# A change to a kernel

A Trainium2 kernel in Tile for eight cores. Each change is traced through the code before it is run; then its result is given, and at the end why.

## The inputs

From the reference program:

~~~python
D_MODEL = 1024
BATCH = 1
SEQ = 512
DEPTH = 1
CHUNK = 64
EPS = 1e-6
LRU_WIDTH = D_MODEL
LRU_HEADS = 8
LRU_HEAD_DIM = LRU_WIDTH // LRU_HEADS
LRU_CONV = 4
LRU_C = 8.0
CONV_WIDTH = D_MODEL
CONV_GROUPS = 8
CONV_K = 3
N_BRANCHES = 2
IN_COLS = 2 * LRU_WIDTH + 3 * CONV_WIDTH + N_BRANCHES * D_MODEL
PEER_HEADS = 8
PEER_NKEYS = 128
PEER_N = PEER_NKEYS * PEER_NKEYS
PEER_DKEY = 256
PEER_HALF = PEER_DKEY // 2
PEER_TOPK = 16
PEER_BLOCK = 128
kernel_name = "hybrid_rglru_shortconv_peer"
_drawn_inputs = setup_float32
def setup_float32(seed: int = 0) -> dict:
    key = jax.random.key(0)
    ks = jax.random.split(key, 20)
    f = jnp.float32
    L = DEPTH
    def nrm(k, shape, scale):
        return jax.random.normal(k, shape, f) * scale
    x = nrm(ks[0], (BATCH, SEQ, D_MODEL), 1.0)
    norm1_g = 1.0 + nrm(ks[1], (L, D_MODEL), 0.02)
    w_in = nrm(ks[2], (L, D_MODEL, IN_COLS), D_MODEL ** -0.5)
    conv_a_w = nrm(ks[3], (L, LRU_CONV, LRU_WIDTH), LRU_CONV ** -0.5)
    conv_a_b = nrm(ks[4], (L, LRU_WIDTH), 0.01)
    w_a = nrm(ks[5], (L, LRU_HEADS, LRU_HEAD_DIM, LRU_HEAD_DIM), LRU_HEAD_DIM ** -0.5)
    b_a = nrm(ks[6], (L, LRU_WIDTH), 0.01)
    w_x = nrm(ks[7], (L, LRU_HEADS, LRU_HEAD_DIM, LRU_HEAD_DIM), LRU_HEAD_DIM ** -0.5)
    b_x = nrm(ks[8], (L, LRU_WIDTH), 0.01)
    a_init = jax.random.uniform(ks[9], (L, LRU_WIDTH), f, 0.9, 0.999)
    sig = a_init ** (1.0 / LRU_C)
    lru_lambda = jnp.log(sig) - jnp.log1p(-sig)
    conv_b_w = nrm(ks[10], (L, CONV_K, CONV_WIDTH), CONV_K ** -0.5)
    w_out = nrm(ks[11], (L, D_MODEL, D_MODEL), D_MODEL ** -0.5)
    norm2_g = 1.0 + nrm(ks[12], (L, D_MODEL), 0.02)
    peer_wq = nrm(ks[13], (L, D_MODEL, PEER_HEADS * PEER_DKEY), D_MODEL ** -0.5)
    peer_subkeys = nrm(ks[14], (L, PEER_HEADS, 2, PEER_NKEYS, PEER_HALF), PEER_HALF ** -0.5)
    peer_u = nrm(ks[15], (L, PEER_N, D_MODEL), D_MODEL ** -0.5)
    peer_v = nrm(ks[16], (L, PEER_N, D_MODEL), PEER_HEADS ** -0.5)
    final_g = 1.0 + nrm(ks[17], (D_MODEL,), 0.02)
    return {"x": x, "norm1_g": norm1_g, "w_in": w_in, "conv_a_w": conv_a_w, "conv_a_b": conv_a_b,
            "w_a": w_a, "b_a": b_a, "w_x": w_x, "b_x": b_x, "lru_lambda": lru_lambda,
            "conv_b_w": conv_b_w, "w_out": w_out, "norm2_g": norm2_g, "peer_wq": peer_wq,
            "peer_subkeys": peer_subkeys, "peer_u": peer_u, "peer_v": peer_v, "final_g": final_g}
def setup_float32(seed=0):
    import zlib
    import numpy as np
    out = dict(_drawn_inputs(seed))
    spreads = {}
    factors = {'b_a': 51.297, 'b_x': 38.198, 'final_g': 8.238}
    for name, (base, spread) in spreads.items():
        noise = np.random.default_rng([zlib.crc32(name.encode()), seed]).standard_normal(out[name].shape)
        drawn = base * np.exp(spread * noise) if base else spread * noise
        out[name] = __import__('jax').numpy.asarray(drawn.astype(out[name].dtype))
    for name, factor in factors.items():
        out[name] = (out[name] * factor).astype(out[name].dtype)
    return out
def setup_inputs():
    return {k: jnp.asarray(v).astype(jnp.bfloat16) for k, v in setup_float32(0).items()}
~~~

## The kernel

This version passes the check below.

~~~python
from concourse import mybir
import concourse.bass as bass
from concourse.masks import make_identity
BF = mybir.dt.bfloat16
F32 = mybir.dt.float32
U32 = mybir.dt.uint32
A = mybir.AluOpType
AF = mybir.ActivationFunctionType
AX = mybir.AxisListType
GROUPS = [list(range(8))]
EPS = 1e-6
def input_shard_spec():
    a = ("core_a", "core_b", "hbm")
    return {
        "conv_a_w": (None, None, a),
        "conv_a_b": (None, a),
        "w_a": (None, a, None, None),
        "b_a": (None, a),
        "w_x": (None, a, None, None),
        "b_x": (None, a),
        "lru_lambda": (None, a),
        "conv_b_w": (None, None, a),
        "peer_wq": (None, None, a),
        "peer_subkeys": (None, a, None, None, None),
        "peer_u": (None, a, None),
        "peer_v": (None, a, None),
    }
def kernel(tc, ins, outs):
    nc = tc.nc
    pid = nc.sync.partition_id()
    out = outs[0][0]
    E = mybir.EngineType
    with tc.sbuf_pool(name="sb", bufs=1) as sb, tc.psum_pool(name="ps", bufs=1) as ps:
        mgr = [sb.tile([128, 8, 32], BF, name=f"mgr{h}") for h in range(2)]
        xall = [sb.tile([128, 8, 8, 32], BF, name=f"xall{h}") for h in range(2)]
        pk = [sb.tile([128, 96], BF, name=f"pk{h}") for h in range(2)]
        gt = [sb.tile([128, 8, 256], BF, name=f"gt{m}") for m in range(4)]
        orx = [sb.tile([64, 8, 256], BF, name=f"orx{m}") for m in range(3)]
        orl = [sb.tile([128, n], BF, name=f"orl{d}") for d, n in enumerate((512, 384, 128))]
        fin = [sb.tile([128, 1024], BF, name=f"fin{m}") for m in range(3)]
        fil = [sb.tile([128, 512], BF, name=f"fil{d}") for d in range(2)]
        shared = [t[:] for t in mgr + xall + pk + gt + orx + orl + fin + fil]
        with tc.collective(replica_groups=GROUPS, shared_outs=shared, sems=21) as cc:
            sems = list(cc.sems)
            def send(dst, src, **how):
                sem = sems.pop(0)
                inc = cc.remote_dma_broadcast_einops(dst, src, remote_sem=sem, **how)
                cc.wait_inc(sem, inc, acquire=[dst])
            K = dict(tc=tc, nc=nc, ins=ins, out=out, sb=sb, ps=ps, pid=pid, send=send, mgr=mgr,
                     xall=xall, pk=pk, gt=gt, orx=orx, orl=orl, fin=fin, fil=fil)
            with tc.manual_schedule(engines={E.PE, E.DVE, E.Activation, E.SP, E.Pool}):
                with tc.sbuf_pool(name="arena", bufs=1) as arena:
                    body(arena=arena, **K)
def rstd(nc, r, ms, nhalf, eps=EPS):
    nc.gpsimd.tensor_scalar(out=r, in0=ms, scalar1=eps, scalar2=None, op0=A.add)
    nc.gpsimd.tensor_tensor(out=r, in0=r, in1=nhalf[0 : r.shape[0], 0:1], op=A.pow)
class At:
    def __init__(self, arena, offset):
        self.arena, self.offset = arena, offset
    def tile(self, shape, dtype, name, bufs=1):
        n = {BF: 2, F32: 4, U32: 4}[dtype]
        for s in shape[1:]:
            n *= s
        n = (n + 31) // 32 * 32
        if not hasattr(self, "seen"):
            self.seen = {}
        if name not in self.seen:
            self.seen[name] = self.offset
            self.offset += n * bufs
        return self.arena.tile(shape, dtype, name=name, bufs=bufs, offset=self.seen[name])
def body(*, tc, nc, ins, out, sb, arena, ps, pid, send, mgr, xall, pk, gt, orx, orl, fin, fil):
    V, S, T, P = nc.vector, nc.scalar, nc.tensor, nc.gpsimd
    ld = nc.sync.dma_start
    a_x, a_w, a_v, ea = At(arena, 0), At(arena, 16384), At(arena, 30720), At(arena, 63488)
    def mm_tile(name="mm", bufs=4):
        return ps.tile([128, 512], F32, name=name, bufs=bufs)
    def tp_tile():
        return ps.tile([128, 8, 128], BF, name="tp", bufs=2)
    lam = ea.tile([1, 128], BF, name="lam")
    nc.scalar.dma_start(out=lam[:], in_=ins["lru_lambda"][:, :])
    a_g = At(arena, 47104)
    g1 = a_g.tile([128, 1024], BF, name="g1")
    nc.scalar.dma_start(out=g1[:], in_=ins["norm1_g"][0:1, :].broadcast_to([128, 1024]))
    rows = ea.tile([10, 128], BF, name="rows")
    nhalf = sb.tile([128, 1], F32, name="nhalf")
    P.memset(nhalf[:], -0.5)
    P.dma_start(out=rows[0:4], in_=ins["conv_a_w"][0])
    P.dma_start(out=rows[7:10], in_=ins["conv_b_w"][0])
    x = a_x.tile([128, 4, 1024], BF, name="x")
    xsrc = ins["x"][0].rearrange("(m p) d -> m p d", p=128)
    win = a_w.tile([128, 8, 7, 128], BF, name="win")
    wsrc = ins["w_in"][0].rearrange("(k p) (s c) -> s p k c", p=128, s=7)
    def ld_x(m):
        ld(out=x[:, m], in_=xsrc[m])
    def ld_w(s):
        ld(out=win[:, :, s], in_=wsrc[s][:, :, bass.ds(pid * 128, 128)])
    ld_x(0)
    ld_x(1)
    ld_w(0)
    ld_w(1)
    ld(out=rows[4:5], in_=ins["conv_a_b"][:, :])
    ld(out=rows[5:6], in_=ins["b_a"][:, :])
    ld(out=rows[6:7], in_=ins["b_x"][:, :])
    ld_x(2)
    wa = ea.tile([128, 2, 128], BF, name="wa")
    ld(out=wa[:, 0], in_=ins["w_a"][0, 0])
    ld(out=wa[:, 1], in_=ins["w_x"][0, 0])
    ld_x(3)
    for s in (4, 2, 3, 5, 6):
        ld_w(s)
    xo = ea.tile([64, 1024], BF, name="xo")
    for m in range(4):
        ld(out=xo[m * 16 : m * 16 + 16], in_=ins["x"][0][bass.ds(pid * 16 + m * 128, 16), :])
    g2T = sb.tile([128, 4, 2], BF, name="g2T")
    g2src = ins["norm2_g"][0].rearrange("(b k j r) -> b j k r", b=4, k=4, r=2)
    for b in range(4):
        nc.gpsimd.dma_start(out=g2T[b * 32 : b * 32 + 32], in_=g2src[b])
    wop = a_v.tile([128, 8, 4, 128, 2], BF, name="wop")
    wo_src = ins["w_out"][0].rearrange("(k p) d -> p k d", p=128)
    a_wo = At(arena, 0), At(arena, 55296)
    wout = []
    for q in range(4):
        wout.append(a_wo[q // 2].tile([128, 2, 1024], BF, name=f"wout{q // 2}", bufs=2))
        ld(out=wout[q][:], in_=wo_src[:, 2 * q : 2 * q + 2])
    usrc = ins["peer_u"][0].rearrange("(n i) (b c) -> b i n c", i=32, b=4)
    ur = {}
    def ld_u(e):
        ur[e] = a_v.tile([128, 8, 256], BF, name="ur", bufs=4)
        for b in range(4):
            ld(out=ur[e][b * 32 : b * 32 + 32], in_=usrc[b][:, 8 * e : 8 * e + 8])
    wq = sb.tile([128, 8, 256], BF, name="wq")
    sk = ea.tile([128, 2, 128], BF, name="sk")
    seen = sb.tile([1, 8], BF, name="seen")
    def hold(ap):
        ld(out=seen[:], in_=ap)
    ident = sb.tile([128, 128], BF, name="ident")
    make_identity(nc, ident[:])
    onesb = sb.tile([128, 128], BF, name="onesb")
    V.memset(onesb[:], 1.0)
    onesf = sb.tile([32, 128], F32, name="onesf")
    V.memset(onesf[:], 1.0)
    xap = ea.tile([128, 515], BF, name="xap")
    V.memset(xap[:, 0:3], 0.0)
    cvp = ea.tile([128, 514], BF, name="cvp")
    V.memset(cvp[:, 0:2], 0.0)
    wt = mm_tile("va", 2)
    def warm_up(n):
        for _ in range(n):
            T.matmul(wt[:, 0:128], lhsT=onesb[:], rhs=onesb[:], start=True, stop=True)
    warm_up(18)
    lt = mm_tile()
    T.matmul(lt[:, 0:1], lhsT=lam[:], rhs=onesb[0:1, 0:1], start=True, stop=True)
    sp = ea.tile([128, 1], F32, name="sp")
    S.activation(sp[:], lt[:, 0:1], AF.Softplus, scale=-1.0)
    c4 = ea.tile([128, 1], F32, name="c4")
    V.tensor_scalar(out=c4[:], in0=sp[:], scalar1=-4.0, scalar2=None, op0=A.mult)
    warm_up(28)
    warm = ea.tile([128, 1], F32, name="warm")
    ss = ea.tile([128, 4], F32, name="ss")
    mse = ea.tile([128, 4], F32, name="mse")
    xT = a_x.tile([128, 8, 512], BF, name="xT")
    junk = a_g.tile([128, 1024], BF, name="junk")
    xn, r1 = {}, {}
    def squares(m):
        S.activation(junk[:], x[:, m], AF.Square, scale=1.0 / 32, accum_out=ss[:, m : m + 1])
        r1[m] = mse[:, m : m + 1]
        rstd(nc, r1[m], ss[:, m : m + 1], nhalf)
    def gain(m):
        xn[m] = ea.tile([128, 1024], BF, name="xn", bufs=2)
        V.tensor_tensor(out=xn[m][:], in0=x[:, m], in1=g1[:], op=A.mult)
    def scale(m):
        for d in (0, 512):
            V.tensor_scalar(out=xn[m][:, d : d + 512], in0=xn[m][:, d : d + 512],
                            scalar1=r1[m], scalar2=None, op0=A.mult)
    flipped = {}
    def flip(m, eng):
        tp = flipped[m] = tp_tile()
        for k in range(8):
            T.transpose(tp[:, k], xn[m][:, k * 128 : k * 128 + 128], ident[:])
        if eng is not None:
            flip_out(m, eng)
    def flip_half(m, d, eng):
        dst = xT[:, d : d + 4, m * 128 : m * 128 + 128]
        (V.tensor_copy if eng is V else S.copy)(dst, flipped[m][:, d : d + 4])
    def flip_out(m, eng):
        flip_half(m, 0, eng)
        flip_half(m, 4, eng)
    def proj(s, h, acc):
        for k in range(8):
            T.matmul(acc, lhsT=win[:, k, s], rhs=xT[:, k, h * 256 : h * 256 + 256], start=k == 0,
                     stop=k == 7)
    def f32t(name):
        return ea.tile([128, 256], F32, name=name, bufs=1)
    def bft(name):
        return ea.tile([128, 256], BF, name=name, bufs=1)
    vec = sb.tile([128, 10], F32, name="vec")
    hb = ea.tile([128, 2], F32, name="hb")
    dg = ea.tile([128, 7, 128], BF, name="dg")
    def diag(*cols):
        for q, col in cols:
            V.tensor_scalar(out=dg[:, q], in0=ident[:], scalar1=vec[:, col : col + 1],
                            scalar2=None, op0=A.mult)
    def vectors():
        vt = tp_tile()
        T.transpose(vt[:, 0, 0:10], rows[:], ident[0:10, 0:10])
        V.tensor_copy(vec[:], vt[:, 0, 0:10])
        diag((0, 0), (1, 1), (2, 2), (3, 3))
        P.tensor_scalar(out=hb[:], in0=vec[:, 5:7], scalar1=0.5, scalar2=None, op0=A.mult)
    hh = ea.tile([128, 512], F32, name="hh")
    W = [dict() for _ in range(2)]
    def lru_conv(h):
        w, c = W[h], h * 256
        acc = mm_tile()
        for q in range(4):
            T.matmul(acc[:, 0:256], lhsT=dg[:, q], rhs=xap[:, c + q : c + q + 256], start=q == 0,
                     stop=q == 3)
        w["xc"] = bft(f"xc{h}")
        S.activation(w["xc"][:], acc[:, 0:256], AF.Identity, bias=vec[:, 4:5])
    def lru_gates(h):
        lru_gates_mm(h)
        lru_gates_dve(h)
    def lru_gates_mm(h):
        w = W[h]
        acc = mm_tile()
        for q in range(2):
            T.matmul(acc[:, q * 256 : q * 256 + 256], lhsT=wa[:, q], rhs=w["xc"][:], start=True,
                     stop=True)
        w["tr"], w["ti"] = f32t(f"tr{h}"), f32t(f"ti{h}")
        S.activation(w["tr"][:], acc[:, 0:256], AF.Tanh, scale=0.5, bias=hb[:, 0:1])
        w["tl"], w["al"] = f32t(f"tl{h}"), f32t(f"al{h}")
        S.activation(w["tl"][:], w["tr"][:], AF.Tanh, scale=c4[:], bias=c4[:])
        S.activation(w["al"][:], w["tr"][:], AF.Exp, scale=c4[:], bias=c4[:])
        S.activation(w["ti"][:], acc[:, 256:512], AF.Tanh, scale=0.5, bias=hb[:, 1:2])
    def lru_gates_dve(h):
        w = W[h]
        w["a2"] = f32t(f"a2{h}")
        V.tensor_tensor(out=w["a2"][:], in0=w["al"][:], in1=w["al"][:], op=A.mult)
        V.scalar_tensor_tensor(out=w["a2"][:], in0=w["a2"][:], scalar=1.0, in1=w["tl"][:],
                               op0=A.add, op1=A.mult)
        w["ix"] = f32t(f"ix{h}")
        V.scalar_tensor_tensor(out=w["ix"][:], in0=w["ti"][:], scalar=1.0, in1=w["xc"][:],
                               op0=A.add, op1=A.mult)
    def lru_root(h):
        w = W[h]
        w["sq"] = f32t(f"sq{h}")
        S.activation(w["sq"][:], w["a2"][:], AF.Sqrt, scale=-1.0)
    def lru_scan(h):
        w, c = W[h], h * 256
        V.scalar_tensor_tensor(out=w["ix"][:], in0=w["sq"][:], scalar=0.25, in1=w["ix"][:],
                               op0=A.mult, op1=A.mult)
        V.tensor_tensor_scan(hh[:, c : c + 256], w["al"][:], w["ix"][:],
                             0.0 if h == 0 else hh[:, c - 1 : c], A.mult, A.add)
    pga = ps.tile([128, 512], F32, name="va", bufs=2)
    def gate_in(h):
        w, c = W[h], h * 256
        proj(1, h, pga[:, c : c + 256])
    def gate_poly(h):
        w, c = W[h], h * 256
        w["g3"], w["th"], w["ga"] = f32t(f"g3{h}"), f32t(f"th{h}"), f32t(f"ga{h}")
        V.tensor_copy(w["ga"][:], pga[:, c : c + 256])
        V.tensor_tensor(out=w["g3"][:], in0=w["ga"][:], in1=w["ga"][:], op=A.mult)
        V.tensor_scalar(out=w["g3"][:], in0=w["g3"][:], scalar1=0.044715, scalar2=1.0, op0=A.mult,
                        op1=A.add)
        V.tensor_tensor(out=w["g3"][:], in0=w["g3"][:], in1=w["ga"][:], op=A.mult)
    def gate_tanh(h):
        w = W[h]
        S.activation(w["th"][:], w["g3"][:], AF.Tanh, scale=0.7978845608028654)
    def gate_out(h):
        w = W[h]
        V.scalar_tensor_tensor(out=w["g3"][:], in0=w["th"][:], scalar=1.0, in1=w["ga"][:],
                               op0=A.add, op1=A.mult)
    def xa_in(h):
        acc = mm_tile()
        proj(0, h, acc[:, 0:256])
        S.copy(xap[:, 3 + h * 256 : 259 + h * 256], acc[:, 0:256])
    def cv_in(h):
        cv_in_c(h)
        cv_in_v(h)
    def cv_in_c(h):
        w, c = W[h], h * 256
        acc = mm_tile()
        proj(4, h, acc[:, 0:256])
        w["cb"] = bft(f"cb{h}")
        S.copy(w["cb"][:], acc[:, 0:256])
    def cv_in_v(h):
        w, c = W[h], h * 256
        acc = mm_tile()
        proj(2, h, acc[:, 0:256])
        V.tensor_tensor(out=cvp[:, 2 + c : 258 + c], in0=acc[:, 0:256], in1=w["cb"][:], op=A.mult)
    def cv_conv(h):
        w, c = W[h], h * 256
        w["py"] = mm_tile("va", 2) if h == 0 else mm_tile()
        for q in range(3):
            T.matmul(w["py"][:, 0:256], lhsT=dg[:, 4 + q], rhs=cvp[:, c + q : c + q + 256],
                     start=q == 0, stop=q == 2)
    def cv_out(h):
        w = W[h]
        acc = mm_tile()
        proj(3, h, acc[:, 0:256])
        w["bb"] = bft(f"bb{h}")
        S.copy(w["bb"][:], acc[:, 0:256])
        w["yb"] = f32t(f"yb{h}")
    def cv_mul(h):
        w = W[h]
        V.tensor_tensor(out=w["yb"][:], in0=w["py"][:, 0:256], in1=w["bb"][:], op=A.mult)
    def sig(h, s):
        w = W[h]
        acc = mm_tile()
        proj(s, h, acc[:, 0:256])
        w[s] = f32t(f"sg{s}{h}")
        S.activation(w[s][:], acc[:, 0:256], AF.Tanh, scale=0.5)
    def merge_a(h):
        w = W[h]
        V.scalar_tensor_tensor(out=w["g3"][:], in0=w[5][:], scalar=1.0, in1=w["g3"][:], op0=A.add,
                               op1=A.mult)
    def merge_h(h):
        w, c = W[h], h * 256
        V.tensor_tensor(out=w["g3"][:], in0=w["g3"][:], in1=hh[:, c : c + 256], op=A.mult)
    def merge(h):
        w, c = W[h], h * 256
        V.scalar_tensor_tensor(out=w["yb"][:], in0=w[6][:], scalar=1.0, in1=w["yb"][:], op0=A.add,
                               op1=A.mult)
        mg = ea.tile([128, 8, 32], BF, name="mg", bufs=2)
        V.tensor_tensor(out=mg[:].rearrange("p s (m i) -> p m s i", m=2),
                        in0=w["g3"][:].rearrange("p (m s i) -> p m s i", m=2, s=8),
                        in1=w["yb"][:].rearrange("p (m s i) -> p m s i", m=2, s=8), op=A.add)
        send(mgr[h][:], mg[:], rearrange="R p S f -> S p R f")
        hold(mg[0:1, 0, 0:8])
    uT = sb.tile([128, 4, 16, 128, 2], BF, name="uT")
    def uflip(e):
        src = ur[e // 2][:, e % 2 * 4 : e % 2 * 4 + 4].rearrange("p n c -> p (n c)").bitcast(U32)
        V.transpose(
            out=uT[:, :, e].rearrange("p k n r -> p k (n r)").bitcast(U32).rearrange(
                "p k (n i) -> p k n i", i=32),
            in_=src.rearrange("p (n k j) -> p k n j", n=4, k=4))
    skT = sb.tile([128, 2, 128], BF, name="skT")
    def kflip():
        tp = tp_tile()
        for hf in range(2):
            T.transpose(tp[:, hf], sk[:, hf], ident[:])
        V.tensor_copy(skT[:], tp[:, 0:2])
    xoT = ea.tile([128, 8, 64], BF, name="xoT")
    def oflip():
        tp = tp_tile()
        for k in range(8):
            for b in range(4):
                c = b * 256 + k // 2 * 64 + k % 2
                T.transpose(tp[b * 32 : b * 32 + 32, k, 0:64], xo[:, c : c + 63 : 2],
                            ident[0:64, 0:64])
        S.copy(xoT[:], tp[:, :, 0:64])
    hh2 = [sb.tile([128, 8, 32], BF, name=f"hh2{h}") for h in range(2)]
    g2b = g2T[:].rearrange("p k r -> p (k r)").unsqueeze(2).broadcast_to([128, 8, 32])
    def wo_mm(h):
        w = W[h]
        acc = mm_tile()
        w["wo"] = acc[:, 0:256].rearrange("p (k t) -> p k t", t=32)
        for r in range(8):
            for k in range(8):
                T.matmul(w["wo"][:, k], lhsT=wop[:, r, k // 2, :, k % 2], rhs=mgr[h][:, r],
                         start=(r, k) == (0, 0), stop=r == 7, skip_group_check=True)
    def wo_order(eng, r):
        eng.tensor_copy(wop[:, r].rearrange("p k (b j) r -> p k b (j r)", b=4),
                        wout[r // 2][:, r % 2].rearrange("p (b k c) -> p k b c", b=4, k=4))
    a_ns = At(arena, 0), At(arena, 8192)
    def norm2(h):
        w = W[h]
        hT = a_ns[h].tile([128, 8, 32], F32, name=f"hT{h}")
        V.scalar_tensor_tensor(out=hT[:], in0=w["wo"], scalar=0.5,
                               in1=xoT[:, :, h * 32 : h * 32 + 32], op0=A.mult, op1=A.add)
        hsq = a_ns[h].tile([128, 8, 32], BF, name=f"hsq{h}")
        V.tensor_tensor(out=hsq[:], in0=hT[:], in1=hT[:], op=A.mult)
        hg = a_ns[h].tile([128, 8, 32], F32, name=f"hg{h}")
        V.tensor_tensor(out=hg[:], in0=hT[:], in1=g2b, op=A.mult)
        w["hT"], w["hsq"], w["hg"] = hT, hsq, hg
    def norm2_sum(h, inside):
        w = W[h]
        hT, hsq = w["hT"], w["hsq"]
        sm = mm_tile()
        for k in range(8):
            T.matmul(sm[0:32, 0:1], lhsT=hsq[:, k], rhs=onesb[:, 0:1], start=k == 0, stop=k == 7)
        ms2 = a_ns[h].tile([32, 2], F32, name=f"ms2{h}")
        V.tensor_scalar(out=ms2[:, 0:1], in0=sm[0:32, 0:1], scalar1=1.0 / 1024, scalar2=None,
                        op0=A.mult)
        r2 = ms2[:, 1:2]
        rstd(nc, r2, ms2[:, 0:1], nhalf)
        inside()
        dr = a_ns[h].tile([32, 32], F32, name=f"dr{h}")
        V.tensor_scalar(out=dr[:], in0=ident[0:32, 0:32], scalar1=r2, scalar2=None,
                        op0=A.mult)
        w["dr"] = dr
    def norm2_out(h):
        w = W[h]
        hT, hg, dr = w["hT"], w["hg"], w["dr"]
        bc = mm_tile()
        T.matmul(bc[:, 0:32], lhsT=onesf[:], rhs=dr[:], start=True, stop=True)
        xs = a_ns[h].tile([128, 8, 32], BF, name=f"xs{h}")
        V.tensor_tensor(out=xs[:], in0=hg[:],
                        in1=bc[:, 0:32].unsqueeze(1).broadcast_to([128, 8, 32]), op=A.mult)
        send(xall[h][:].rearrange("p r k f -> p r (k f)"), xs[:].rearrange("p k f -> p (k f)"),
             repeat="R p f -> S p R f")
        hold(xs[0:1, 0, 0:8])
        P.tensor_copy(hh2[h][:], hT[:])
    qT = [sb.tile([128, 2, 2, 128], BF, name=f"qT{h}") for h in range(2)]
    def query(h):
        acc = mm_tile()
        for hf in range(2):
            o = acc[:, hf * 256 : hf * 256 + 256]
            for k in range(8):
                T.matmul(o, lhsT=wq[:, k, hf * 128 : hf * 128 + 128], rhs=xall[h][:, :, k, :],
                         start=k == 0, stop=k == 7)
        for hf in range(2):
            o = acc[:, hf * 256 : hf * 256 + 256]
            S.copy(qT[h][:, hf].rearrange("p m (r i) -> p m r i", i=16),
                   o.rearrange("p (r m i) -> p m r i", r=8, m=2))
    def scores(h):
        sc = mm_tile()[:].rearrange("p (m f n) -> p m f n", m=2, f=2)
        for m in range(2):
            for hf in range(2):
                T.matmul(sc[:, m, hf], lhsT=qT[h][:, hf, m], rhs=skT[:, hf], start=True, stop=True)
        return sc
    a_k = At(arena, 16384)
    def best16(rows):
        for s, t, x, rest in rows:
            V.max(t[:, 0:8], s)
        for s, t, x, rest in rows:
            V.match_replace(rest[:], t[:, 0:8], s, -3.0e38)
        for s, t, x, rest in rows:
            V.max_index(x[:, 0:8], t[:, 0:8], s)
        for s, t, x, rest in rows:
            V.max(t[:, 8:16], rest[:])
        for s, t, x, rest in rows:
            V.max_index(x[:, 8:16], t[:, 8:16], rest[:])
    def topk(h, sc):
        top = sb.tile([128, 2, 2, 16], F32, name="top", bufs=2)
        idx = sb.tile([128, 2, 2, 16], U32, name="idx", bufs=2)
        rows = [(sc[:, m, f], top[:, m, f], idx[:, m, f],
                 a_k.tile([128, 128], F32, name=f"rest{m}{f}")) for m in range(2)
                for f in range(2)]
        best16(rows)
        return top, idx
    SLOTS = (0, 0, 1, 16), (16, 1, 3, 8), (40, 4, 4, 4), (56, 8, 8, 1)
    first = sb.tile([128, 16, 16], BF, name="first")
    dd = sb.tile([128, 2, 2, 16], BF, name="dd")
    idp = sb.tile([128, 2, 17], BF, name="idp")
    def slot_tables():
        last = 0
        for lo, a0, na, nb in SLOTS:
            P.iota(first[:, a0 : a0 + na], [[nb, na], [0, 16]], base=lo, channel_multiplier=0,
                   allow_small_or_imprecise_dtypes=True)
            P.memset(dd[:, :, 1, a0 : a0 + 1], float(lo - last))
            if na > 1:
                P.memset(dd[:, :, 1, a0 + 1 : a0 + na], float(nb))
            last = lo + (na - 1) * nb
        P.memset(idp[:, :, 0:1], 0.0)
    def topk_pairs(top, idx):
        cand = sb.tile([128, 2, 64], F32, name="cand", bufs=1)
        for lo, a0, na, nb in SLOTS:
            sh = [128, 2, na, nb]
            V.tensor_tensor(
                out=cand[:, :, lo : lo + na * nb].rearrange("p m (a b) -> p m a b", b=nb),
                in0=top[:, :, 0, a0 : a0 + na].unsqueeze(3).broadcast_to(sh),
                in1=top[:, :, 1, 0:nb].unsqueeze(2).broadcast_to(sh), op=A.add)
        best = sb.tile([128, 2, 16], F32, name="best", bufs=1)
        pos = sb.tile([128, 2, 16], U32, name="pos", bufs=1)
        best16([(cand[:, m], best[:, m], pos[:, m],
                 a_k.tile([128, 128], F32, name=f"rest{m}0")[:, 0:64]) for m in range(2)])
        sh = [128, 2, 16]
        dl = sb.tile(sh, F32, name="dl", bufs=1)
        V.tensor_tensor(out=dl[:], in0=best[:], in1=best[:, :, 0:1].broadcast_to(sh),
                        op=A.subtract)
        th = sb.tile(sh, F32, name="th", bufs=1)
        return dict(dl=dl, th=th, pos=pos, idx=idx)
    def topk_exp(w):
        S.activation(w["th"][:], w["dl"][:], AF.Tanh, scale=0.5)
    def topk_codes(w):
        sh, pos, idx, th = [128, 2, 16], w["pos"], w["idx"], w["th"]
        ijg = sb.tile([128, 2, 3, 16], BF, name="ijg", bufs=2)
        V.tensor_copy(idp[:, :, 1:17], idx[:, :, 0])
        ib = sb.tile(sh, BF, name="ib", bufs=1)
        V.tensor_copy(ib[:], idx[:, :, 1])
        posb = sb.tile(sh, BF, name="posb", bufs=1)
        V.tensor_copy(posb[:], pos[:])
        V.tensor_tensor(out=dd[:, :, 0], in0=idp[:, :, 1:17], in1=idp[:, :, 0:16], op=A.subtract)
        ge = a_k.tile([128, 2, 16, 16], BF, name="ge")
        prd = a_k.tile([128, 2, 2, 16, 16], BF, name="prd")
        V.tensor_tensor(out=ge[:], in0=posb[:].unsqueeze(2).broadcast_to([128, 2, 16, 16]),
                        in1=first[:].unsqueeze(1).broadcast_to([128, 2, 16, 16]), op=A.is_ge)
        for m in range(2):
            V.tensor_tensor(out=prd[:, m], in0=ge[:, m].unsqueeze(1).broadcast_to([128, 2, 16, 16]),
                            in1=dd[:, m].unsqueeze(3).broadcast_to([128, 2, 16, 16]), op=A.mult)
        ab = sb.tile([128, 2, 2, 16], F32, name="ab", bufs=1)
        V.tensor_reduce(out=ab[:].rearrange("p m c k -> p (m c) k"),
                        in_=prd[:].rearrange("p m c a k -> p (m c) k a"), axis=AX.X, op=A.add)
        V.tensor_tensor(out=posb[:], in0=posb[:], in1=ab[:, :, 1], op=A.subtract)
        V.tensor_copy(ijg[:, :, 0], ab[:, :, 0])
        V.tensor_tensor(out=ge[:], in0=posb[:].unsqueeze(2).broadcast_to([128, 2, 16, 16]),
                        in1=iot[:, 0:16].unsqueeze(1).broadcast_to([128, 2, 16, 16]),
                        op=A.is_equal)
        V.tensor_tensor(out=ge[:], in0=ge[:], in1=ib[:].unsqueeze(3).broadcast_to([128, 2, 16, 16]),
                        op=A.mult)
        with nc.allow_low_precision(reason="one index below 128"):
            V.tensor_reduce(out=ijg[:, :, 1], in_=ge[:].rearrange("p m b k -> p m k b"), axis=AX.X,
                            op=A.add)
        den = sb.tile(sh, F32, name="den", bufs=1)
        V.tensor_scalar(out=den[:], in0=th[:], scalar1=-1.0, scalar2=1.0, op0=A.mult, op1=A.add)
        rden = sb.tile(sh, F32, name="rden", bufs=1)
        V.reciprocal(rden[:], den[:])
        ex = sb.tile(sh, F32, name="ex", bufs=1)
        V.scalar_tensor_tensor(out=ex[:], in0=th[:], scalar=1.0, in1=rden[:], op0=A.add,
                               op1=A.mult)
        zz = sb.tile([128, 2], F32, name="zz", bufs=1)
        V.tensor_reduce(out=zz[:], in_=ex[:], axis=AX.X, op=A.add)
        rz = sb.tile([128, 2], F32, name="rz", bufs=1)
        V.reciprocal(rz[:], zz[:])
        V.tensor_tensor(out=ijg[:, :, 2], in0=ex[:], in1=rz[:].unsqueeze(2).broadcast_to(sh),
                        op=A.mult)
        return ijg
    def picks(h, ijg):
        tq = tp_tile()
        for m in range(2):
            T.transpose(tq[0:48, m], ijg[:, m].rearrange("p c k -> p (c k)"), ident[:])
        psd = sb.tile([48, 8, 2, 16], BF, name="psd", bufs=2)
        S.copy(psd[:].rearrange("p s m i -> p m s i"),
               tq[0:48, 0:2].rearrange("p m (s i) -> p m s i", i=16))
        if h == 0:
            hold(psd[0:1, 0, 0, 0:8])
        send(pk[h][:], psd[:].rearrange("p s m i -> p s (m i)"),
             rearrange="R (c k) S f -> S (R k) (c f)", sizes={"c": 3})
    la = At(arena, 63488)
    onehot = {}
    def gates(m):
        ijg = pk[m // 2][:].rearrange("p (c m i) -> p c m i", m=2, c=3)[:, :, m % 2]
        bc = lambda c: ijg[:, c].unsqueeze(1).broadcast_to([128, 128, 16])
        oa = la.tile([128, 128, 16], BF, name="oa", bufs=2)
        ob = la.tile([128, 128, 16], BF, name="ob", bufs=2)
        V.tensor_tensor(out=ob[:], in0=iot[:], in1=bc(1), op=A.is_equal)
        V.tensor_tensor(out=oa[:], in0=iot[:], in1=bc(0), op=A.is_equal)
        (P if m % 2 else V).tensor_tensor(out=oa[:], in0=oa[:], in1=bc(2), op=A.mult)
        onehot[m] = oa, ob
    gss = {}
    def gmat(m, qs=range(4)):
        oa, ob = onehot[m]
        if m not in gss:
            gss[m] = la.tile([128, 8, 16, 16], BF, name="gs", bufs=2)
        gs = gss[m]
        for q in qs:
            gp = mm_tile()[:].rearrange("p (t i) -> p t i", t=4)
            for t in range(4):
                T.matmul(gp[:, t], lhsT=ob[:, :, 4 * q + t], rhs=oa[:, :, 4 * q + t],
                         start=True, stop=True)
            S.copy(gs[:, :, :, 4 * q : 4 * q + 4].rearrange("p s i t -> p t (s i)"), gp)
        if qs[-1] == 3:
            send(gt[m][:], gs[:].rearrange("p s i t -> p s (i t)"),
                 rearrange="R p S f -> S p R f")
    act = [At(arena, 8192 * h).tile([128, 16, 256], BF, name=f"act{h}") for h in range(2)]
    def ublock(h, e):
        acc = mm_tile()
        for q in range(2):
            for k in range(8):
                T.matmul(acc[:, q * 256 : q * 256 + 256], lhsT=uT[:, k // 2, e + q, :, k % 2],
                         rhs=xall[h][:, :, k, :], start=k == 0, stop=k == 7)
        S.activation(act[h][:, e : e + 2].rearrange("p e t -> p (e t)"), acc[:],
                     AF.Gelu_apprx_tanh)
    hps = {}
    def gated(m):
        hp = la.tile([128, 16, 128], BF, name="hp", bufs=3)
        V.tensor_tensor(
            out=hp[:].rearrange("p e (r i) -> p e r i", i=16),
            in0=act[m // 2][:].rearrange("p e (r m i) -> p e r m i", r=8, m=2)[:, :, :, m % 2],
            in1=gt[m][:].rearrange("p r (e i) -> p e r i", i=16), op=A.mult)
        hps[m] = hp
    def vblock(m, inside):
        hp = hps[m]
        os = la.tile([128, 1024], BF, name="os", bufs=2)
        acc = [mm_tile("va", 2) if m % 2 == 0 else mm_tile() for _ in range(2)]
        for e in range(16):
            for d in range(2):
                T.matmul(acc[d][:], lhsT=hp[:, e], rhs=v[e // 8][:, e % 8, d * 512 : d * 512 + 512],
                         start=e == 0, stop=e == 15)
            inside(e)
        S.copy(os[:, 0:512], acc[0][:])
        V.tensor_copy(os[:, 512:1024], acc[1][:])
        send(orx[m][:], os[:], rearrange="R (S i) (c f) -> S (c i) R f", sizes={"c": 4})
    PARTS = (0, 512), (512, 384), (896, 128)
    def vblock_last(m, inside):
        hp = hps[m]
        os = la.tile([128, 1024], BF, name="os", bufs=2)
        for d, (c, n) in enumerate(PARTS):
            acc = mm_tile()
            for e in range(16):
                T.matmul(acc[:, 0:n], lhsT=hp[:, e], rhs=v[e // 8][:, e % 8, c : c + n],
                         start=e == 0, stop=e == 15)
                inside(d, e)
            S.copy(os[:, c : c + n], acc[:, 0:n])
            send(orl[d][:], os[:, c : c + n], rearrange="R (S i) f -> S (R i) f")
        hold(os[0:1, 1016:1024])
    ys = {}
    a_y = At(arena, 16384)
    def resid(m, d):
        if m not in ys:
            ys[m] = [mm_tile() for _ in range(2)]
        c = m % 2 * 16
        for k in range(8):
            o = ys[m][d][0:16].rearrange("p (b k j r) -> p k r b j", b=2, k=4, r=2)[:, k // 2, k % 2]
            T.matmul(o, lhsT=hh2[m // 2][:, k, c : c + 16],
                     rhs=ident[:, d * 64 : d * 64 + 64], start=k == 0, stop=False,
                     skip_group_check=True)
    fin_t = {}
    def fin_sum(m, d):
        if d == 0:
            fin_t[m] = (a_y.tile([16, 1024], BF, name="yo"), a_y.tile([16, 1024], F32, name="yg"),
                        la.tile([16, 5], F32, name="s3"), a_y.tile([16, 512], BF, name="yj"))
        yo, yg, s3, yj = fin_t[m]
        c, n = PARTS[d]
        y = ys[m][c // 512][0:16, c % 512 : c % 512 + n]
        T.matmul(y, lhsT=sel[:], rhs=orl[d][:], start=False, stop=True, skip_group_check=True)
        S.activation(yj[:, 0:n], y, AF.Square, scale=1.0 / 32, accum_out=s3[:, d : d + 1])
        V.tensor_tensor(out=yg[:, c : c + n], in0=y, in1=gf[:, c : c + n], op=A.mult)
        if d == 1:
            P.tensor_scalar(out=s3[:, 3:4], in0=s3[:, 0:1], scalar1=s3[:, 1:2], scalar2=EPS,
                            op0=A.add, op1=A.add)
    def fin_out(m):
        yo, yg, s3, yj = fin_t[m]
        r3 = s3[:, 4:5]
        S.activation(r3, s3[:, 2:3], AF.Sqrt, bias=s3[:, 3:4])
        V.reciprocal(r3, r3)
        for a, b in (0, 512), (512, 640):
            V.tensor_scalar(out=yo[:, a:b], in0=yg[:, a:b], scalar1=r3, scalar2=None, op0=A.mult)
        S.activation(yo[:, 640:1024], yg[:, 640:1024], AF.Copy, scale=r3)
        for d in range(2):
            send(fil[d][:], yo[:, d * 512 : d * 512 + 512], repeat="R i f -> S (R i) f")
        for d in range(2):
            ld(out=out[m * 128 : m * 128 + 128, d * 512 : d * 512 + 512], in_=fil[d][:])
    hr = {}
    dummy = sb.tile([16, 1], F32, name="dummy")
    def hflip(h):
        ht = la.tile([128, 256], BF, name="ht", bufs=2)
        V.transpose(out=ht[:].rearrange("p (k j r) -> p k r j", k=4, r=2),
                    in_=hh2[h][:].rearrange("p (k r) t -> p k r t", r=2))
        for m in range(2 * h, 2 * h + 2):
            if m < 3:
                hr[m] = la.tile([64, 256], BF, name="hr", bufs=3)
                for c in range(4):
                    r = c * 32 + m % 2 * 16
                    ld(out=hr[m][c * 16 : c * 16 + 16], in_=ht[r : r + 16])
    def row_sum(m):
        y = a_y.tile([64, 256], F32, name="ry", bufs=2)
        V.tensor_reduce(out=y[:], in_=orx[m][:].rearrange("p r f -> p f r"), axis=AX.X, op=A.add)
        V.tensor_tensor(out=y[:], in0=y[:], in1=hr[m][:], op=A.add)
        yj = a_y.tile([64, 256], BF, name="rj", bufs=2)
        sq = la.tile([64, 3], F32, name="rsq", bufs=2)
        S.activation(yj[:], y[:], AF.Square, scale=1.0 / 32, accum_out=sq[:, 0:1])
        V.tensor_tensor(out=y[:], in0=y[:], in1=gfc[:], op=A.mult)
        fin_t[m] = y, sq
    def row_out(m):
        y, sq = fin_t[m]
        o = mm_tile()
        T.matmul(o[0:64, 0:1], lhsT=selc[:], rhs=sq[:, 0:1], start=True, stop=True)
        V.tensor_scalar(out=sq[:, 1:2], in0=o[0:64, 0:1], scalar1=EPS, scalar2=None, op0=A.add)
        P.tensor_tensor(out=sq[:, 2:3], in0=sq[:, 1:2], in1=nhalf[0:64], op=A.pow)
        yo = a_y.tile([64, 256], BF, name="ro", bufs=2)
        V.tensor_scalar(out=yo[:], in0=y[:], scalar1=sq[:, 2:3], scalar2=None, op0=A.mult)
        send(fin[m][:], yo[:], repeat="R (c i) f -> S (R i) (c f)", sizes={"c": 4})
        if m < 2:
            store(m)
    def store(m):
        ld(out=out[m * 128 : m * 128 + 128, :], in_=fin[m][:])
    squares(0)
    squares(1)
    S.activation(warm[:], sp[:], AF.Exp, scale=-1.0)
    gain(0)
    gain(1)
    scale(0)
    flip(0, None)
    scale(1)
    flip(1, None)
    for m in range(2):
        flip_half(m, 0, V)
        flip_half(m, 4, S)
    squares(2)
    xa_in(0)
    gain(2)
    vectors()
    gate_in(0)
    squares(3)
    scale(2)
    lru_conv(0)
    flip(2, None)
    gain(3)
    diag((4, 7), (5, 8), (6, 9))
    lru_gates_mm(0)
    iot = sb.tile([128, 128, 16], BF, name="iot")
    scale(3)
    P.iota(iot[:], [[1, 128], [0, 16]], base=0, channel_multiplier=0,
           allow_small_or_imprecise_dtypes=True)
    cv_in_c(0)
    gate_poly(0)
    gate_tanh(0)
    flip(3, None)
    lru_gates_dve(0)
    cv_in_v(0)
    flip_out(2, V)
    lru_root(0)
    cv_out(0)
    cv_conv(0)
    lru_scan(0)
    gate_out(0)
    flip_out(3, V)
    cv_mul(0)
    sig(0, 5)
    merge_a(0)
    merge_h(0)
    sig(0, 6)
    merge(0)
    xa_in(1)
    for r in range(4):
        wo_order(P, r)
    ld_u(0)
    ld_u(1)
    wqsrc = ins["peer_wq"][0].rearrange("(b k j r) c -> b j k (r c)", b=4, k=4, r=2)
    for b in range(4):
        ld(out=wq[b * 32 : b * 32 + 32].rearrange("p (k r) c -> p k (r c)", r=2), in_=wqsrc[b])
    ld(out=sk[:], in_=ins["peer_subkeys"][0, 0].rearrange("h n k -> n h k"))
    ld_u(2)
    ld_u(3)
    slot_tables()
    gate_in(1)
    gate_poly(1)
    lru_conv(1)
    cv_in_c(1)
    oflip()
    for r in range(4, 6):
        wo_order(V, r)
    cv_in_v(1)
    for r in range(6, 8):
        wo_order(V, r)
    wo_mm(0)
    norm2(0)
    lru_gates_mm(1)
    cv_out(1)
    norm2_sum(0, lambda: uflip(0))
    gate_tanh(1)
    cv_conv(1)
    sig(1, 5)
    uflip(1)
    norm2_out(0)
    lru_gates_dve(1)
    lru_root(1)
    sig(1, 6)
    kflip()
    uflip(2)
    query(0)
    lru_scan(1)
    gate_out(1)
    merge_a(1)
    merge_h(1)
    cv_mul(1)
    merge(1)
    uflip(3)
    sc0 = scores(0)
    ublock(0, 0)
    uflip(4)
    uflip(5)
    t0 = topk(0, sc0)
    ld_u(4)
    ld_u(5)
    ublock(0, 2)
    wo_mm(1)
    norm2(1)
    uflip(6)
    uflip(7)
    ublock(0, 4)
    w0 = topk_pairs(*t0)
    ld_u(6)
    ld_u(7)
    norm2_sum(1, lambda: uflip(8))
    ublock(0, 6)
    norm2_out(1)
    uflip(9)
    uflip(10)
    uflip(11)
    sel = sb.tile([128, 16], BF, name="sel")
    with nc.allow_low_precision(reason="0/1 sums are exact"):
        V.tensor_reduce(out=sel[:], in_=ident[:].rearrange("p (r i) -> p i r", i=16),
                        axis=AX.X, op=A.add)
    selc = sb.tile([64, 64], F32, name="selc")
    V.tensor_copy(selc[:].rearrange("p (c i) -> p c i", c=4),
                  sel[0:64].unsqueeze(1).broadcast_to([64, 4, 16]))
    ublock(0, 8)
    for e in range(12, 16):
        uflip(e)
    topk_exp(w0)
    v = [At(arena, 30720 + 16384 * n).tile([128, 8, 1024], BF, name=f"v{n}") for n in range(2)]
    vsrc = ins["peer_v"][0].rearrange("(e j) d -> j e d", j=128)
    def ld_v(e):
        ld(out=v[e // 8][:, e % 8 : e % 8 + 2], in_=vsrc[:, e : e + 2])
    hold(uT[0:1, 0, 15, 0:4].rearrange("p a b -> p (a b)"))
    for e in range(0, 8, 2):
        ld_v(e)
    ijg0 = topk_codes(w0)
    ublock(0, 10)
    query(1)
    sc1 = scores(1)
    t1 = topk(1, sc1)
    ublock(0, 12)
    w1 = topk_pairs(*t1)
    ublock(0, 14)
    picks(0, ijg0)
    topk_exp(w1)
    ijg1 = topk_codes(w1)
    for e in range(8, 16, 2):
        ld_v(e)
    gf = a_y.tile([16, 1024], BF, name="gf")
    ld(out=gf[:], in_=ins["final_g"][:].rearrange("(o d) -> o d", o=1).broadcast_to([16, 1024]))
    gfc = a_y.tile([64, 256], BF, name="gfc")
    for c in range(4):
        ld(out=gfc[c * 16 : c * 16 + 16],
           in_=ins["final_g"][c * 256 : c * 256 + 256].rearrange("(o d) -> o d", o=1).broadcast_to(
               [16, 256]))
    for p in range(8):
        ublock(1, 2 * p)
        if p == 0:
            gates(0)
            gates(1)
        if p == 2:
            picks(1, ijg1)
        if p == 3:
            hflip(0)
            hflip(1)
        if p >= 4:
            gmat(p // 2 - 2, range(p % 2 * 2, p % 2 * 2 + 2))
    gates(2)
    gated(0)
    gates(3)
    gated(1)
    def under_gates(e):
        if 4 <= e < 8:
            gmat(2, range(e - 4, e - 3))
        if e >= 12:
            gmat(3, range(e - 12, e - 11))
    vblock(0, under_gates)
    gated(2)
    def under_rows(m):
        def inside(e):
            if e == 3:
                row_sum(m)
            if e == 13:
                row_out(m)
        return inside
    vblock(1, under_rows(0))
    gated(3)
    vblock(2, under_rows(1))
    def under(d, e):
        if (d, e) == (0, 3):
            row_sum(2)
        if (d, e) == (1, 7):
            row_out(2)
        if (d, e) == (1, 8):
            S.activation(dummy[:], nhalf[0:16], AF.Sqrt, scale=-1.0)
        if (d, e) == (2, 8):
            resid(3, 0)
    vblock_last(3, under)
    store(2)
    fin_sum(3, 0)
    resid(3, 1)
    fin_sum(3, 1)
    fin_sum(3, 2)
    fin_out(3)
~~~

## The check

Each version is built for the chip and then run in the instruction-level simulator with its race detector on. The run must end, and the outputs must be finite and agree with the reference within bounds. A version can fail by a data race, a semaphore race, a deadlock, NaN or inf, wrong values, a read of memory that it has not written, or a refusal by the build. The simulator fills memory that was never written with NaN and refuses most reads of bytes that still belong to an earlier tile. Tile gives a tile its slot at its first write; tiles of one tag take their slots in the order in which the code first writes them, while other ready work may be reordered; a deadlock over slots is found when the kernel is built.

## Change 1, to the kernel above

~~~diff
--- before.py
+++ after.py
@@ -112,9 +112,6 @@
     for m in range(4):
         ld(out=xo[m * 16 : m * 16 + 16], in_=ins["x"][0][bass.ds(pid * 16 + m * 128, 16), :])
     g2T = sb.tile([128, 4, 2], BF, name="g2T")
-    g2src = ins["norm2_g"][0].rearrange("(b k j r) -> b j k r", b=4, k=4, r=2)
-    for b in range(4):
-        nc.gpsimd.dma_start(out=g2T[b * 32 : b * 32 + 32], in_=g2src[b])
     wop = a_v.tile([128, 8, 4, 128, 2], BF, name="wop")
     wo_src = ins["w_out"][0].rearrange("(k p) d -> p k d", p=128)
     a_wo = At(arena, 0), At(arena, 55296)
@@ -125,7 +122,7 @@
     usrc = ins["peer_u"][0].rearrange("(n i) (b c) -> b i n c", i=32, b=4)
     ur = {}
     def ld_u(e):
-        ur[e] = a_v.tile([128, 8, 256], BF, name="ur", bufs=4)
+        ur[e] = At(arena, 47104 + e % 4 * 4096).tile([128, 8, 256], BF, name=f"ur{e % 4}")
         for b in range(4):
             ld(out=ur[e][b * 32 : b * 32 + 32], in_=usrc[b][:, 8 * e : 8 * e + 8])
     wq = sb.tile([128, 8, 256], BF, name="wq")
@@ -445,7 +442,7 @@
     def slot_tables():
         last = 0
         for lo, a0, na, nb in SLOTS:
-            P.iota(first[:, a0 : a0 + na], [[nb, na], [0, 16]], base=lo, channel_multiplier=0,
+            P.iota(first[:, :, a0 : a0 + na], [[0, 16], [nb, na]], base=lo, channel_multiplier=0,
                    allow_small_or_imprecise_dtypes=True)
             P.memset(dd[:, :, 1, a0 : a0 + 1], float(lo - last))
             if na > 1:
@@ -483,14 +480,14 @@
         V.tensor_tensor(out=dd[:, :, 0], in0=idp[:, :, 1:17], in1=idp[:, :, 0:16], op=A.subtract)
         ge = a_k.tile([128, 2, 16, 16], BF, name="ge")
         prd = a_k.tile([128, 2, 2, 16, 16], BF, name="prd")
-        V.tensor_tensor(out=ge[:], in0=posb[:].unsqueeze(2).broadcast_to([128, 2, 16, 16]),
+        V.tensor_tensor(out=ge[:], in0=posb[:].unsqueeze(3).broadcast_to([128, 2, 16, 16]),
                         in1=first[:].unsqueeze(1).broadcast_to([128, 2, 16, 16]), op=A.is_ge)
         for m in range(2):
             V.tensor_tensor(out=prd[:, m], in0=ge[:, m].unsqueeze(1).broadcast_to([128, 2, 16, 16]),
-                            in1=dd[:, m].unsqueeze(3).broadcast_to([128, 2, 16, 16]), op=A.mult)
+                            in1=dd[:, m].unsqueeze(2).broadcast_to([128, 2, 16, 16]), op=A.mult)
         ab = sb.tile([128, 2, 2, 16], F32, name="ab", bufs=1)
         V.tensor_reduce(out=ab[:].rearrange("p m c k -> p (m c) k"),
-                        in_=prd[:].rearrange("p m c a k -> p (m c) k a"), axis=AX.X, op=A.add)
+                        in_=prd[:].rearrange("p m c k a -> p (m c) k a"), axis=AX.X, op=A.add)
         V.tensor_tensor(out=posb[:], in0=posb[:], in1=ab[:, :, 1], op=A.subtract)
         V.tensor_copy(ijg[:, :, 0], ab[:, :, 0])
         V.tensor_tensor(out=ge[:], in0=posb[:].unsqueeze(2).broadcast_to([128, 2, 16, 16]),
@@ -535,7 +532,7 @@
         ob = la.tile([128, 128, 16], BF, name="ob", bufs=2)
         V.tensor_tensor(out=ob[:], in0=iot[:], in1=bc(1), op=A.is_equal)
         V.tensor_tensor(out=oa[:], in0=iot[:], in1=bc(0), op=A.is_equal)
-        (P if m % 2 else V).tensor_tensor(out=oa[:], in0=oa[:], in1=bc(2), op=A.mult)
+        P.tensor_tensor(out=oa[:], in0=oa[:], in1=bc(2), op=A.mult)
         onehot[m] = oa, ob
     gss = {}
     def gmat(m, qs=range(4)):
@@ -713,6 +710,9 @@
     sig(0, 6)
     merge(0)
     xa_in(1)
+    g2src = ins["norm2_g"][0].rearrange("(b k j r) -> b j k r", b=4, k=4, r=2)
+    for b in range(4):
+        nc.gpsimd.dma_start(out=g2T[b * 32 : b * 32 + 32], in_=g2src[b])
     for r in range(4):
         wo_order(P, r)
     ld_u(0)
@@ -734,6 +734,13 @@
     cv_in_v(1)
     for r in range(6, 8):
         wo_order(V, r)
+    sel = sb.tile([128, 16], BF, name="sel")
+    with nc.allow_low_precision(reason="0/1 sums are exact"):
+        V.tensor_reduce(out=sel[:], in_=ident[:].rearrange("p (r i) -> p i r", i=16),
+                        axis=AX.X, op=A.add)
+    selc = sb.tile([64, 64], F32, name="selc")
+    V.tensor_copy(selc[:].rearrange("p (c i) -> p c i", c=4),
+                  sel[0:64].unsqueeze(1).broadcast_to([64, 4, 16]))
     wo_mm(0)
     norm2(0)
     lru_gates_mm(1)
@@ -757,8 +764,8 @@
     cv_mul(1)
     merge(1)
     uflip(3)
+    ublock(0, 0)
     sc0 = scores(0)
-    ublock(0, 0)
     uflip(4)
     uflip(5)
     t0 = topk(0, sc0)
@@ -766,48 +773,35 @@
     ld_u(5)
     ublock(0, 2)
     wo_mm(1)
-    norm2(1)
     uflip(6)
     uflip(7)
-    ublock(0, 4)
-    w0 = topk_pairs(*t0)
+    norm2(1)
     ld_u(6)
     ld_u(7)
+    ublock(0, 4)
     norm2_sum(1, lambda: uflip(8))
+    uflip(9)
     ublock(0, 6)
     norm2_out(1)
-    uflip(9)
-    uflip(10)
-    uflip(11)
-    sel = sb.tile([128, 16], BF, name="sel")
-    with nc.allow_low_precision(reason="0/1 sums are exact"):
-        V.tensor_reduce(out=sel[:], in_=ident[:].rearrange("p (r i) -> p i r", i=16),
-                        axis=AX.X, op=A.add)
-    selc = sb.tile([64, 64], F32, name="selc")
-    V.tensor_copy(selc[:].rearrange("p (c i) -> p c i", c=4),
-                  sel[0:64].unsqueeze(1).broadcast_to([64, 4, 16]))
+    for e in range(10, 16):
+        uflip(e)
     ublock(0, 8)
-    for e in range(12, 16):
-        uflip(e)
+    w0 = topk_pairs(*t0)
     topk_exp(w0)
     v = [At(arena, 30720 + 16384 * n).tile([128, 8, 1024], BF, name=f"v{n}") for n in range(2)]
     vsrc = ins["peer_v"][0].rearrange("(e j) d -> j e d", j=128)
     def ld_v(e):
         ld(out=v[e // 8][:, e % 8 : e % 8 + 2], in_=vsrc[:, e : e + 2])
-    hold(uT[0:1, 0, 15, 0:4].rearrange("p a b -> p (a b)"))
     for e in range(0, 8, 2):
         ld_v(e)
     ijg0 = topk_codes(w0)
     ublock(0, 10)
     query(1)
+    ublock(0, 12)
     sc1 = scores(1)
     t1 = topk(1, sc1)
-    ublock(0, 12)
-    w1 = topk_pairs(*t1)
     ublock(0, 14)
     picks(0, ijg0)
-    topk_exp(w1)
-    ijg1 = topk_codes(w1)
     for e in range(8, 16, 2):
         ld_v(e)
     gf = a_y.tile([16, 1024], BF, name="gf")
@@ -817,33 +811,36 @@
         ld(out=gfc[c * 16 : c * 16 + 16],
            in_=ins["final_g"][c * 256 : c * 256 + 256].rearrange("(o d) -> o d", o=1).broadcast_to(
                [16, 256]))
+    gates(0)
+    w1 = topk_pairs(*t1)
+    gates(1)
+    topk_exp(w1)
+    ijg1 = topk_codes(w1)
+    hflip(0)
+    hflip(1)
+    gated(0)
     for p in range(8):
         ublock(1, 2 * p)
-        if p == 0:
-            gates(0)
-            gates(1)
-        if p == 2:
+        if p in (5, 6):
+            gmat(0, range(2 * p - 10, 2 * p - 8))
+    def under_gates(e):
+        if e == 0:
             picks(1, ijg1)
-        if p == 3:
-            hflip(0)
-            hflip(1)
-        if p >= 4:
-            gmat(p // 2 - 2, range(p % 2 * 2, p % 2 * 2 + 2))
-    gates(2)
-    gated(0)
-    gates(3)
-    gated(1)
-    def under_gates(e):
-        if 4 <= e < 8:
-            gmat(2, range(e - 4, e - 3))
+            gates(2)
+            gated(1)
+            gates(3)
+        if 2 <= e < 6:
+            gmat(1, range(e - 2, e - 1))
         if e >= 12:
-            gmat(3, range(e - 12, e - 11))
+            gmat(2, range(e - 12, e - 11))
     vblock(0, under_gates)
     gated(2)
     def under_rows(m):
         def inside(e):
             if e == 3:
                 row_sum(m)
+            if m == 0 and 6 <= e < 10:
+                gmat(3, range(e - 6, e - 5))
             if e == 13:
                 row_out(m)
         return inside
~~~

### Trace

1. The hunks, in order.
- The `g2T` loads leave the setup part and reappear after `xa_in(1)`, still on the Pool queue.
- `ur` changes from one tag with four slots to four tags `ur0`..`ur3`, at 47104 + e%4·4096.
- `first`, `ge`, `prd` and the reduce view exchange their k and a axes in the position decode.
- `gates` always multiplies on Pool.
- `sel` and `selc` are built earlier, before `wo_mm(0)`.
- `scores(0)` follows `ublock(0, 0)`; `norm2(1)`, the uflips and `topk_pairs(*t0)` move; the `hold` on `uT` is removed.
- `scores(1)` follows `ublock(0, 12)`; `topk_pairs(*t1)`, `topk_exp(w1)` and `topk_codes(w1)` move behind the loads of `gf` and `gfc`.
- `gates(0)`, `gates(1)`, both hflips and `gated(0)` stand before the `ublock(1, ..)` loop; `gmat(0)` to `gmat(3)`, `gates(2)`, `gates(3)`, `gated(1)` and `picks(1, ..)` are respread.

2. `g2T`. Its only reader is `g2b` in `norm2`. The first call, `norm2(0)`, is written after the new DMAs, so `g2T` has its writer first. These DMAs share the Pool queue with `wo_order(P, r)`, which reads `wout` and waits on nothing that `g2T` produces. The move is sound.

3. `ur`. One tile is 8·256·2 = 4096 bytes. The old tag followed `wop` (8·4·128·2·2 = 16384 bytes from 30720), so it began at 47104 and ended at 63488. The new addresses are 47104, 51200, 55296 and 59392, ending at 63488: the same bytes.
- e = 0: `ur0`, read by `uflip(0)` and `uflip(1)`.
- e = 4: `ur0` again, written after both of those.
- e = 7: `ur3`, whose former tile `ur[3]` is read by `uflip(6)` and `uflip(7)`, both written before `ld_u(7)`.

No load needs a slot that a later-written uflip still reads.

4. Decode axes. For slot row (16, 1, 3, 8) the iota pattern `[[0, 16], [8, 3]]` fills `first[:, :, 1:4]`, which is 16 by 3, with 16, 24, 32 for every k. `ge` becomes [m, k, a] from `posb` unsqueezed at 3. `dd[:, m]` is [c, a], unsqueezed at 2 to [c, 1, a], matching `prd` as [c, k, a]. The reduce `"p m c k a -> p (m c) k a"` sums over a. The second use of `ge` overwrites all of it as [m, b, k], as its own reduce expects. The values are unchanged.

5. Pool multiply in `gates`. `oa` and `pk` are SBUF, and the Trainium skill's GPSIMD page forbids that engine only PSUM operands. The operand is legal.

6. `sel` reads `ident`, built in setup; `selc` reads `sel`. Both still precede `row_out` and `fin_sum`.

7. Does removing the `hold` free `v` too early? The `v0` bytes, 30720 to 47104, are those of `wop`, last read by `wo_mm(1)`. The `v1` bytes are those of `ur0`..`ur3`, last read by `uflip(15)`. Both readers are written before the matching `ld_v`, so tile releases give the order. The `hold` was only a delay on the SP queue.

8. Do the moved top-k calls still have their scratch? `a_k = At(arena, 16384)` and `a_y = At(arena, 16384)` start at the same byte. In `a_k`, `rest00`, `rest01`, `rest10` and `rest11` take 128·4 = 512 bytes each, 16384 to 18432; `ge` takes 2·16·16·2 = 1024, to 19456; `prd` takes 2048, to 21504. In `a_y`, `gf` is 1024·2 = 2048 bytes, 16384 to 18432, and `gfc` is 512 bytes, 18432 to 18944. So `gf` covers every `rest` tile exactly, and `gfc` lies on the first half of `ge`.

9. The order of writers on those bytes. Before: `topk_pairs(*t1)` and `topk_codes(w1)`, then `gf` and `gfc`. After: `topk(1, sc1)`, then `ld(out=gf[:], ...)` and the `gfc` loads, then `gates(0)`, then `w1 = topk_pairs(*t1)`. That last call asks anew for `rest00` and `rest10` through `a_k.tile([128, 128], F32, name=f"rest{m}0")`, and `match_replace` writes them. They need 16384 to 16896 and 17408 to 17920 while `gf` owns them.

10. When is `gf` released? Its readers are the `V.tensor_tensor(out=yg[...], in1=gf[...])` lines of `fin_sum(3, 0..2)`, at the end. These come behind `topk_pairs(*t1)` on the same Vector queue, and under `manual_schedule` that queue keeps the code's order. They also depend on it as data: `fin_sum(3, ..)` reads `orl`, sent by `vblock_last(3)`, which reads `hps[3]`, which reads `gt[3]` from `gmat(3)`, whose one-hots come from `pk[1]`, sent by `picks(1, ijg1)`, and `ijg1` comes from `topk_codes(w1)`. So `rest00` waits for `gf`, and `gf`'s last reader waits for `rest00`: a cycle.

11. Could `rest00` get the bytes before `gf`? `gf` waits for the `rest` tiles of `topk(1, sc1)` and for `ge` and `prd` of `topk_codes(w0)`. Ahead of it on SP stand the v1 loads, which need the uflips, all earlier on Vector. After `topk(1)` Vector must first do `gates(0)`, which waits for `pk[0]`, a remote send made by `picks(0, ijg0)`. So SP can place `gf` well before Vector comes to `topk_pairs(*t1)`. Where `gf` takes its bytes first, nothing can undo the cycle. `gfc` against `ge` in `topk_codes(w1)` is a second cycle of the same kind: `gfc` is read by `row_sum(0)` to `row_sum(2)`, written later.

12. `gated(0)` reads `gt[0]`. The only writer is the `send(gt[m][:], ...)` in `gmat`, reached when `qs[-1] == 3`. For m = 0 that is p = 6, range(2, 4), inside the loop after `gated(0)`. The `wait_inc` with `acquire=[dst]` is therefore also later. `gated(0)` reads bytes that no printed line has filled, and other cores' writes are unordered with it. `gated(1)`, at e = 0, precedes `gmat(1)` at e = 2..5 in the same way. `gated(2)` and `gated(3)` follow their sends. This is a second certain fault, but one met in a run, not while slots are placed.

13. `gates(3)` at e = 0 takes the `oa`/`ob` slot of m = 1, which `gmat(1)` reads on PE at e = 2..5. Vector waits there for PE. PE at that point needs `hp[0]`, which Vector wrote earlier, and `S.copy` to drain PSUM, so this wait ends.

14. PSUM: `sc0` and `sc1` each hold one of four `mm` slots until their top-k, and neither top-k needs a later PE result. The accumulators of `vblock(1)`, `gmat(3)` and `row_out(0)` need at most two held slots plus rotating ones. No stall is found there.

15. Weighing. Two faults are serious: the slot cycle of `gf` and `gfc` against the second top-k's scratch, and the read of `gt[0]` and `gt[1]` before their sends. The cycle is over slots and is found while the kernel is built, before any simulated read. The forecast is a deadlock at build; should the placement somehow succeed, the read of unwritten `gt[0]` would follow.

Verdict before the run: it deadlocks (chance of passing: 2 in 100).

### Result

The version deadlocked.

~~~text
concourse.bass_interp.DeadlockException: Deadlock detected!
Tile mm_1389 (needed by I-1390, InstMatmult from kernel.py::557) is waiting for a slot of tag 'mm' (without tag= or offset=, a tile's tag is its name) of pool 'ps' (bufs=4); all of that tag's slots are held by mm_1317, mm_1335, mm_1353, mm_1371.
Tile rest00_1245 (needed by I-1249, InstMatchReplace from kernel.py::423) is waiting for a slot of tag 'offset=16384 bytes=512 bufs=1 align_bytes=32' of pool 'arena' (bufs=1); live tiles on the bytes of that tag's free slots: gf_1226.
If the tiles on a line above must be live at the same time, raise bufs= for their tag or give some of them another tag.
If tiles on the same bytes must be live at the same time, give one of them other bytes, for example with offset= or a larger ring window.
Core 0, ins I-1250, InstMatchReplace from kernel.py::423 deadlocked waiting for instruction I-1249, InstMatchReplace from kernel.py::423 to start in instruction I-1250
Core 0, ins I-1251, InstMaxIndex from kernel.py::425 deadlocked waiting for instruction I-1250, InstMatchReplace from kernel.py::423 to start in instruction I-1251
Core 0, ins I-1252, InstMaxIndex from kernel.py::425 deadlocked waiting for instruction I-1251, InstMaxIndex from kernel.py::425 to start in instruction I-1252
Core 0, ins I-1253, InstMax from kernel.py::427 deadlocked waiting for instruction I-1249, InstMatchReplace from kernel.py::423 to complete in instruction I-1253
Core 0, ins I-1253, InstMax from kernel.py::427 deadlocked waiting for instruction I-1252, InstMaxIndex from kernel.py::425 to start in instruction I-1253
Core 0, ins I-1254, InstMax from kernel.py::427 deadlocked waiting for instruction I-1250, InstMatchReplace from kernel.py::423 to complete in instruction I-1254
Core 0, ins I-1254, InstMax from kernel.py::427 deadlocked waiting for instruction I-1253, InstMax from kernel.py::427 to start in instruction I-1254
[cut]
~~~

## Trying a fix

Steps 9 to 11 found this cycle: `rest00_1245` is the new scratch of `topk_pairs(*t1)`, I-1249 its `match_replace`, `gf_1226` the live tile. `mm_1389` stands on another line of the message. Step 12's early `gated(0)` and `gated(1)` are mended too.

~~~diff
--- before.py
+++ after.py
@@ -805,4 +805,9 @@
     for e in range(8, 16, 2):
         ld_v(e)
+    gates(0)
+    w1 = topk_pairs(*t1)
+    gates(1)
+    topk_exp(w1)
+    ijg1 = topk_codes(w1)
     gf = a_y.tile([16, 1024], BF, name="gf")
     ld(out=gf[:], in_=ins["final_g"][:].rearrange("(o d) -> o d", o=1).broadcast_to([16, 1024]))
@@ -812,24 +817,20 @@
            in_=ins["final_g"][c * 256 : c * 256 + 256].rearrange("(o d) -> o d", o=1).broadcast_to(
                [16, 256]))
-    gates(0)
-    w1 = topk_pairs(*t1)
-    gates(1)
-    topk_exp(w1)
-    ijg1 = topk_codes(w1)
     hflip(0)
     hflip(1)
-    gated(0)
     for p in range(8):
         ublock(1, 2 * p)
         if p in (5, 6):
             gmat(0, range(2 * p - 10, 2 * p - 8))
+    gated(0)
     def under_gates(e):
         if e == 0:
             picks(1, ijg1)
             gates(2)
-            gated(1)
             gates(3)
         if 2 <= e < 6:
             gmat(1, range(e - 2, e - 1))
+        if e == 6:
+            gated(1)
         if e >= 12:
             gmat(2, range(e - 12, e - 11))
~~~

`gf` and `gfc` now follow the last use of the `rest` tiles and `ge`, so no top-k call waits for them. `gated(0)` follows the send of p = 6, `gated(1)` that of e = 5. `gates(3)` still holds Vector until `gmat(1)` on PE ends, but PE needs only `hp[0]`, written earlier. The `a_y` layout is unchanged. The remaining risk is a slot or ordering fault in the respread tail that the first deadlock hid. Chance of passing: 85 in 100.

The patched version passed the check.

The run confirms that the patch cures the deadlock for the check; it was not run on a chip. It gives up the early `gf` and `gfc` loads and the early `gated(0)` and `gated(1)`. Neither part was tested alone, so the `gated` moves are unproven. "PE needs only `hp[0]`" is too narrow: PE also needs Activation's `S.copy` drains, as step 13 says. Separate `sb` tiles for `gf` and `gfc`, space uncounted, are another place.

## Why change 1 failed

Of tiles placed by offset on the same bytes, Tile keeps the first writes in program order, and each waits for the last use of the tiles written before it. If the waiting writer stands ahead of that reader on one in-order queue, neither can go on. The rule comes from the code and the message. Before the change, `topk_pairs(*t1)` and `topk_codes(w1)` stood before `gf` and `gfc`, so every user of the scratch was written before these long-lived tiles.

The `mm` line is a consequence: likely four `ublock(1, ..)` results stand undrained because Activation waits at `topk_exp(w1)`.

On a chip. The build stops while the instructions are being ordered, so no program exists and nothing reaches a chip.

The trace in hindsight. The forecast was right. Steps 8 to 10 decided it. Step 11 argues from timing that `gf` can get the bytes first and leaves the other order open; it is not open, because `gf` is first written ahead of the new `rest00` in program order and Tile keeps that order on overlapping bytes. One sentence of step 11 is false by step 8's own numbers: `gf` ends at 18432, where `ge` begins, so `gf` waits for the `rest` tiles, not for `ge` or `prd`; it is `gfc` that waits for `ge`, and `prd`, from 19456, lies under neither. The conclusion does not depend on it. Step 14 did not look at the `ublock(1, ..)` results, which likely fill all four `mm` slots behind `topk_exp(w1)`. The second cycle of step 11, `gfc` against `ge`, is not named in the printed part of the message and was not run alone. Neither was the second fault of step 12, `gated(0)` and `gated(1)` before their sends; the patched version lacks it, with `gated(0)` after the loop that holds `gmat(0)` and `gated(1)` at `e == 6`, after `gmat(1)`.

To carry over. When a change moves a scratch-using call past the load of a long-lived tile, compare their explicit arena offsets in bytes, and check whether that tile's last reader must come after the scratch's writer, by standing behind it on the same in-order queue or by depending on it through data or other queues.
